# A change to a kernel

A Trainium2 kernel in Tile for eight cores. Each change is traced through the code before it is run; then its result is given, and at the end why.

## The inputs

From the reference program:

~~~python
D_MODEL = 1024
BATCH = 1
SEQ = 2048
DEPTH = 1
DELTA_HEAD_DIM = 128
DELTA_WIDTH = D_MODEL // 2
N_DELTA_HEADS = DELTA_WIDTH // DELTA_HEAD_DIM
SHORT_CONV = 5
CHUNK = 64
POOL_WINDOWS = (2, 4, 8, 16)
N_POOL_GROUPS = len(POOL_WINDOWS)
POOL_WIDTH = D_MODEL - DELTA_WIDTH
POOL_GROUP_DIM = POOL_WIDTH // N_POOL_GROUPS
MIX_WIDTH = DELTA_WIDTH + POOL_WIDTH
IN_COLS = 4 * DELTA_WIDTH + 4 * N_DELTA_HEADS + POOL_WIDTH
N_EXPERTS = 16
EC_CAPACITY = 2
EXPERT_FF = 2 * D_MODEL
RMS_EPS = 1e-6
kernel_name = 'hybrid_deltanet_pool_ecmoe_encoder'
_drawn_inputs = setup_float32
def setup_float32(seed: int = 0) -> dict:
    key = jax.random.key(0)
    ks = jax.random.split(key, 20)
    H = N_DELTA_HEADS
    nrm = lambda k, shape, fan_in: jax.random.normal(k, shape, jnp.float32) * (fan_in ** -0.5)
    gain = lambda k, shape: 1.0 + 0.02 * jax.random.normal(k, shape, jnp.float32)
    def dt_bias(k):
        dt = jnp.exp(jax.random.uniform(k, (DEPTH, H), jnp.float32, math.log(1e-3), math.log(1e-1)))
        return dt + jnp.log(-jnp.expm1(-dt))
    return {
        'x': jax.random.normal(ks[0], (BATCH, SEQ, D_MODEL), jnp.float32),
        'norm_mix_w': gain(ks[1], (DEPTH, D_MODEL)),
        'w_in': nrm(ks[2], (DEPTH, D_MODEL, IN_COLS), D_MODEL),
        'conv_w': nrm(ks[3], (DEPTH, SHORT_CONV, 3 * DELTA_WIDTH), SHORT_CONV),
        'a_log_fwd': jnp.log(jax.random.uniform(ks[4], (DEPTH, H), jnp.float32, 1.0, 16.0)),
        'dt_bias_fwd': dt_bias(ks[5]),
        'a_log_bwd': jnp.log(jax.random.uniform(ks[6], (DEPTH, H), jnp.float32, 1.0, 16.0)),
        'dt_bias_bwd': dt_bias(ks[7]),
        'head_norm_w': gain(ks[8], (DEPTH, DELTA_HEAD_DIM)),
        'pool_w': nrm(ks[9], (DEPTH, N_POOL_GROUPS, POOL_GROUP_DIM, POOL_GROUP_DIM), POOL_GROUP_DIM),
        'pool_scale': gain(ks[10], (DEPTH, POOL_WIDTH)),
        'w_out': nrm(ks[11], (DEPTH, MIX_WIDTH, D_MODEL), MIX_WIDTH),
        'norm_ffn_w': gain(ks[12], (DEPTH, D_MODEL)),
        'router_w': nrm(ks[13], (DEPTH, D_MODEL, N_EXPERTS), D_MODEL),
        'expert_w_gate': nrm(ks[14], (DEPTH, N_EXPERTS, D_MODEL, EXPERT_FF), D_MODEL),
        'expert_w_up': nrm(ks[15], (DEPTH, N_EXPERTS, D_MODEL, EXPERT_FF), D_MODEL),
        'expert_w_down': nrm(ks[16], (DEPTH, N_EXPERTS, EXPERT_FF, D_MODEL), EXPERT_FF),
        'norm_final_w': gain(ks[17], (D_MODEL,)),
    }
def setup_float32(seed=0):
    import zlib
    import numpy as np
    out = dict(_drawn_inputs(seed))
    spreads = {}
    factors = {'norm_mix_w': 3.033,
     'a_log_fwd': 3.184,
     'head_norm_w': 5.873,
     'pool_scale': 4.106,
     'norm_ffn_w': 4.433,
     'norm_final_w': 2.876}
    for name, (base, spread) in spreads.items():
        noise = np.random.default_rng([zlib.crc32(name.encode()), seed]).standard_normal(out[name].shape)
        drawn = base * np.exp(spread * noise) if base else spread * noise
        out[name] = __import__('jax').numpy.asarray(drawn.astype(out[name].dtype))
    for name, factor in factors.items():
        out[name] = (out[name] * factor).astype(out[name].dtype)
    return out
def setup_inputs():
    return {k: jnp.asarray(v).astype(jnp.bfloat16) for k, v in setup_float32(0).items()}
~~~

## The kernel

This version passes the check below. Parts that the changes do not touch are left out, as marked.

~~~python
import itertools
import numpy as np
from concourse import mybir, bass
from concourse.libnrt import PhysicalAddress, get_dma_mask_from_physical, logical_to_physical_core_id
BF = mybir.dt.bfloat16
F32 = mybir.dt.float32
H16 = mybir.dt.float16
U32 = mybir.dt.uint32
ALU = mybir.AluOpType
ACT = mybir.ActivationFunctionType
AX = mybir.AxisListType
C8 = ("core_a", "core_b", "hbm")
GROUPS = [list(range(8))]
EPS = 1e-6
OFFSET = 5
NSET = 3
STEPS = (2, -3, -8, -13, -18)
NWA, NWB = 4, 6
def input_shard_spec():
    w = (None, C8, None, None)
    return {"expert_w_gate": w, "expert_w_up": w, "expert_w_down": w}
def _consts():
    i = np.arange(128)
    row, col = i[:, None], i[None, :]
    lev = np.zeros((128, 7, 128), np.float32)
    for n, s in enumerate([1, 2, 4, 8, 16, 32, 64]):
        lev[:, n, :] = ((row // (2 * s)) == (col // (2 * s))) & ((row // s) % 2 == 1) & ((col // s) % 2 == 0)
    halo = np.ones((8, 16, 1), np.float32)
    halo[0, :8] = 0
    halo[7, 8:] = 0
    pw = np.zeros((3, 272, 4, 256), np.float32)
    for v, blk in enumerate((0, 1, 7)):
        for g, w in enumerate((2, 4, 8, 16)):
# ... lines 34 to 40 left out
    base = np.tile(256.0 * np.arange(8).reshape(8, 1, 1), (1, 128, 1))
    pos = np.zeros((128, 16, 2), np.float32)
    for c in range(16):
        pos[:, c, 0] = 2 * i + c % 2
        pos[:, c, 1] = c // 2
    rev = np.eye(128)[::-1]
    ij = np.concatenate([np.eye(128), rev], 1)
    misc = np.zeros((128, 256 + 128 + 32 + 896 + 256), np.float32)
    misc[:, 0:256] = np.arange(256)[None]
    misc[:, 256:384] = np.where(row < col, 0.0, -1.0)
    misc[:, 384:416] = pos.reshape(128, 32)
    misc[:, 416:1312] = lev.reshape(128, 896)
    misc[:, 1312:1568] = np.arange(256)[None] - 1000.0
    f = np.zeros((128, 4, 128), np.float32)
    f[:, 0] = rev
    f[:, 1] = row <= col
    f[:, 2] = np.where(col > row, 1e30, 0.0)
    sgn = np.tile(np.repeat([1.0, -1.0, 1.0, -1.0], 4)[None], (128, 1))
    f[:, 3, 0:16] = sgn
    return dict(ij=ij.astype(np.float16), cf=f.reshape(128, 512).astype(np.float32), halo=halo, base=base.astype(np.float32), pw=pw.astype(np.float16), misc=misc.astype(np.float16))
def kernel(tc, ins, outs):
    nc = tc.nc
    V, S, G, PE = nc.vector, nc.scalar, nc.gpsimd, nc.tensor
# ... lines 64 to 68 left out
    pw_d = nc.inline_tensor(cst["pw"], name="poolwin")
    misc_d = nc.inline_tensor(cst["misc"], name="miscc")
    hall_d = nc.dram_tensor("hall", [2048, 1024], H16)
    acc_d = nc.dram_tensor("acc", [2048, 1024], BF)
    pid = nc.partition_id()
    dirv = pid // 4
    with tc.sbuf_pool(name="sb", bufs=1) as sb, tc.psum_pool(name="ps", bufs=1) as ps:
        pool_u = tc.sbuf_pool(name="pu", bufs=1, side="right", reuse_waits="tile")
        su = pool_u.__enter__()
        pool_st = tc.sbuf_pool(name="pst", bufs=1, side="right", reuse_waits="tile")
        sst = pool_st.__enter__()
        pool_ab = tc.sbuf_pool(name="pab", bufs=1, reuse_waits="tile")
        sab = pool_ab.__enter__()
# ... lines 82 to 84 left out
        for lst, nm in ((Bz, "Bz"), (Zz, "Zz")):
            for j in range(NSET):
                lst.append(sst.tile([128, 6, 4, 128], H16, name=f"{nm}{j}"))
        S.preload_act_table_set("natural_log_exp_and_others")
        mh = sb.tile([128, 8], F32, name="mh")
        V.memset(mh[:], -0.5)
        epst = sb.tile([128, 1], F32, name="epst")
        V.memset(epst[:], EPS)
        def rsq(ap):
            G.tensor_tensor(out=ap, in0=ap, in1=mh[0:ap.shape[0], 0:ap.shape[1]], op=ALU.pow)
        def rsq_act(ap, n):
            S.activation(out=ap, in_=ap, func=ACT.Ln, scale=1.0 / n, bias=epst[0:ap.shape[0], :])
            S.activation(out=ap, in_=ap, func=ACT.Exp, scale=-0.5)
        def big(shape=(128, 512), dt=F32):
            return ps.tile(list(shape), dt, name="big", tag="big", bufs=5)
        x = ins["x"][0]
        xt = sb.tile([128, 2, 1024], BF, name="xt")
        xv = x[bass.ds(pid * 256, 256), :].rearrange("(i p) d -> p i d", p=128)
        xh = sa1.tile([16, 1024], BF, name="xh")
        ij = sb.tile([128, 256], H16, name="ij")
        ident, rev = ij[:, 0:128], ij[:, 128:256]
        vec = sb.tile([68, 128], BF, name="vec")
        hflag = sb.tile([16, 1], F32, name="hflag")
        nc.sync.dma_start(out=xt[:, 0, :], in_=xv[:, 0, :])
        nc.scalar.dma_start(out=ij[:], in_=ij_d[:, :])
        nc.sync.dma_start(out=xh[0:8, :], in_=x[bass.ds((pid * 256 + 2040) % 2048, 8), :])
        nc.sync.dma_start(out=xh[8:16, :], in_=x[bass.ds((pid * 256 + 256) % 2048, 8), :])
        nc.scalar.dma_start(out=vec[60:68, :], in_=ins["norm_mix_w"].rearrange("o (c p) -> (o c) p", p=128))
        nc.sync.dma_start(out=xt[:, 1, :], in_=xv[:, 1, :])
        nc.scalar.dma_start(out=vec[0:60, :], in_=ins["conv_w"][0].rearrange("s (c p) -> (s c) p", p=128))
        nc.scalar.dma_start(out=hflag[:], in_=halo_d[bass.ds(pid, 1), :, :].rearrange("o p f -> (o p) f"))
        alog = sa1.tile([128, 8], BF, name="alog")
        dtb = sa1.tile([128, 2, 2, 4], BF, name="dtb")
# ... lines 118 to 121 left out
        win = [(su if j >= 4 else sa1).tile([128, 8, n], BF, name=f"win{j}") for j, n in enumerate((512, 16, 512, 512, 512, 512))]
        wi = ins["w_in"][0].rearrange("(k p) c -> p k c", p=128)
        cols = (512, 2048, 1024, 0, 1536, 2064)
        for j, a in enumerate(cols):
            nc.sync.dma_start(out=win[j][:], in_=wi[:, :, a:a + win[j].shape[2]])
        wk, wab, wv, wq, wz, wu = win
        cf = sb.tile([128, 4, 128], F32, name="cf")
        G.dma_start(out=cf[:].rearrange("p a b -> p (a b)"), in_=cf_d[:, :])
        revf, trif = cf[:, 0, :], cf[:, 1, :]
        misc = sb.tile([128, 1568], H16, name="misc")
        G.dma_start(out=misc[:], in_=misc_d[:, :])
        iota, trm, pos, iom = misc[:, 0:256], misc[:, 256:384], misc[:, 384:416], misc[:, 1312:1568]
        lev = misc[:, 416:1312].rearrange("p (l s) -> p l s", l=7)
        base = sb.tile([128, 1], F32, name="base")
        G.dma_start(out=base[:], in_=base_d[bass.ds(pid, 1), :, :].rearrange("o p f -> (o p) f"))
        vec2 = sb.tile([13, 128], BF, name="vec2")
        G.dma_start(out=vec2[0:8, :], in_=ins["norm_ffn_w"].rearrange("o (c p) -> (o c) p", p=128))
        G.dma_start(out=vec2[8:9, :], in_=ins["head_norm_w"][:, :])
        G.dma_start(out=vec2[9:13, :], in_=ins["pool_scale"].rearrange("o (c p) -> (o c) p", p=128))
        rwt = sb.tile([128, 8, 16], BF, name="rwt")
        poolw = sb.tile([128, 4, 128], BF, name="poolw")
        pwin = su.tile([128, 3, 1024], H16, name="pwin")
        nc.sync.dma_start(out=poolw[:], in_=ins["pool_w"][0].rearrange("g c d -> c g d"))
        edge = (pid + 6) // 7 + pid // 7
        nc.sync.dma_start(out=pwin[:, 0:2, :], in_=pw_d[bass.ds(edge, 1), 0:256, :].rearrange("o (a p) f -> p (o a) f", p=128))
        nc.sync.dma_start(out=pwin[0:16, 2, :], in_=pw_d[bass.ds(edge, 1), 256:272, :].rearrange("o p f -> p (o f)"))
        nc.sync.dma_start(out=rwt[:], in_=ins["router_w"][0].rearrange("(k p) e -> p k e", p=128))
        ones_b = sb.tile([128, 128], H16, name="ones_b")
        V.memset(ones_b[:], 1.0)
        ones_f = sb.tile([128, 128], F32, name="ones_f")
        V.memset(ones_f[:], 1.0)
        ident_b = sb.tile([128, 128], BF, name="ident_b")
        maskb = sb.tile([128, 128], BF, name="maskb")
        G.tensor_copy(maskb[:], cf[:, 2, :])
        tri16 = sb.tile([128, 2, 128], H16, name="tri16")
        G.tensor_copy(tri16[:, 0], trif)
        G.tensor_scalar(out=tri16[:, 1], in0=trif, scalar1=-1.0, scalar2=None, op0=ALU.mult)
        def keep_warm(n):
            warm = big((128, 128))
            for j in range(n):
                PE.matmul(warm[:], lhsT=ones_b[:], rhs=ones_b[:], start=True, stop=True)
        E_ = mybir.EngineType
# ... lines 164 to 168 left out
        vecT = sb.tile([128, 68], F32, name="vecT")
        wmix = vecT[:, 60:68]
        diag = [(sa1 if w else sab).tile([128, 20, 128], H16, name=f"diag{w}") for w in range(3)]
        def diags(wch, eng):
            for h in range(4):
                for s in range(5):
                    j = 12 * s + 4 * wch + h
                    d = diag[wch][:, 4 * s + h, :]
                    e = eng[h]
                    if e is S:
                        S.mul(d, ident, vecT[:, j:j + 1])
                        continue
                    e.tensor_scalar(out=d, in0=ident, scalar1=vecT[:, j:j + 1], scalar2=None, op0=ALU.mult)
        junk = sb.tile([128, 1024], BF, name="junk")
        junk2 = sab.tile([128, 1024], BF, name="junk2")
        ss = sa1.tile([128, 4], F32, name="ss")
        V.memset(ss[:], 1.0)
        xn = sa1.tile([128, 2, 1024], H16, name="xn")
        xnh = sa1.tile([16, 1024], H16, name="xnh")
        xT = su.tile([128, 8, 272], H16, name="xT")
        S.activation(out=junk[:], in_=xt[:, 0, :], func=ACT.Square, accum_out=ss[:, 0:1])
        rsq_act(ss[:, 0:1], 1024)
        V.tensor_scalar(out=xn[:, 0, :], in0=xt[:, 0, :], scalar1=ss[:, 0:1], scalar2=None, op0=ALU.mult)
        V.scalar_tensor_tensor(out=junk2[:], in0=xt[:, 1, :], scalar=1.0, in1=xt[:, 1, :], op0=ALU.mult, op1=ALU.mult, accum_out=ss[:, 1:2])
# ... lines 193 to 197 left out
        S.activation(out=junk[0:16, :], in_=xh[:], func=ACT.Square, accum_out=ss[0:16, 2:3])
        rsq_act(ss[0:16, 2:3], 1024)
        xps = [big((128, 8, 128), H16) for i in range(3)]
        def norm_x(i):
            if i:
                V.tensor_scalar(out=xn[:, i, :], in0=xt[:, i, :], scalar1=ss[:, i:i + 1], scalar2=None, op0=ALU.mult)
            for k in range(8):
                PE.transpose(xps[i][:, k, :], xn[:, i, 128 * k:128 * k + 128], ident)
        def scale_x(i):
            V.tensor_tensor(out=xT[:, :, 8 + 128 * i:136 + 128 * i], in0=xps[i][:], in1=wmix.unsqueeze(2).broadcast_to([128, 8, 128]), op=ALU.mult)
# ... lines 208 to 211 left out
        V.tensor_tensor(out=ss[0:16, 2:3], in0=ss[0:16, 2:3], in1=hflag[:], op=ALU.mult)
# ... lines 213 to 219 left out
        V.tensor_tensor(out=xT[:, :, 0:8], in0=p[:, :, 0:8], in1=wmix.unsqueeze(2).broadcast_to([128, 8, 8]), op=ALU.mult)
        V.tensor_tensor(out=xT[:, :, 264:272], in0=p[:, :, 8:16], in1=wmix.unsqueeze(2).broadcast_to([128, 8, 8]), op=ALU.mult)
        keep_warm(6)
        Mg = sab.tile([128, 8, 2, 2], F32, name="Mg")
        nea = sa1.tile([128, 8], F32, name="nea")
        sp = sa1.tile([128, 3, 2, 16], F32, name="sp")
        gb = sa1.tile([128, 2, 2, 2, 4], F32, name="gb")
# ... lines 227 to 246 left out
        def gate_beta_rev():
            p = big((128, 2, 2, 4))
            PE.matmul(p[:], lhsT=revf, rhs=gb[:, :, 1], start=True, stop=True)
            for i in range(2):
                V.tensor_copy(Mg[:, 4:8, 1 - i].rearrange("p h w -> p w h"), p[:, i])
        Mk = sab.tile([128, 8, 2, 256], H16, name="Mk")
        Mq = sab.tile([128, 8, 2, 256], H16, name="Mq")
        pr = [(sa1 if w else sab).tile([128, 4, 260], H16, name=f"pr{w}") for w in range(3)]
        ssq = sab.tile([128, 2, 2, 4], F32, name="ssq")
        def proj(wch, w, hs):
            for h in hs:
                p = big((128, 260))
                for k in range(8):
                    PE.matmul(p[:], lhsT=w[:, k, 128 * h:128 * h + 128], rhs=xT[:, k, 6:266], start=(k == 0), stop=(k == 7))
                if h % 2:
                    S.copy(pr[wch][:, h, :], p[:])
                else:
                    V.tensor_copy(pr[wch][:, h, :], p[:])
        def conv(wch, i, out=None):
            p = big()
            for h in range(4):
                for s in range(5):
                    PE.matmul(p[:, 128 * h:128 * h + 128], lhsT=pr[wch][:, h, 128 * i + s:128 * i + s + 128], rhs=diag[wch][:, 4 * s + h, :], start=(s == 0), stop=(s == 4))
            if out is not None:
                S.activation(out=out, in_=p[:].rearrange("p (h d) -> p h d", h=4), func=ACT.Silu)
            return p
        def reverse(Mx, i, eng):
            p = big((128, 4, 128))
            PE.matmul(p[:], lhsT=rev, rhs=Mx[:, 0:4, i, 128:256], start=True, stop=True)
            if eng is S:
                S.copy(Mx[:, 4:8, 1 - i, 128:256], p[:])
            else:
                V.tensor_copy(Mx[:, 4:8, 1 - i, 128:256], p[:])
        sls = {}
        def conv_silu(wch, i):
            t = sab.tile([128, 4, 128], H16, name="sl", bufs=4)
            sls[wch, i] = t
            if wch:
                conv(wch, i, t[:])
                return
            p = conv(wch, i)
            th = sab.tile([128, 512], F32, name="th", bufs=2)
            S.activation(out=th[:], in_=p[:], func=ACT.Tanh, scale=0.5)
            V.scalar_tensor_tensor(out=t[:].rearrange("p h d -> p (h d)"), in0=th[:], scalar=1.0, in1=p[:], op0=ALU.add, op1=ALU.mult)
        def norms(wch):
            q = 1 if wch == 0 else 0
            for i in range(2):
                t = sls[wch, i]
                for h in range(4):
                    if q and h < 2:
                        S.activation(out=junk2[:, 128 * h:128 * h + 128], in_=t[:, h, :], func=ACT.Square, accum_out=ssq[:, q, i, h:h + 1])
                    else:
                        V.scalar_tensor_tensor(out=junk[:, 128 * h:128 * h + 128], in0=t[:, h, :], scalar=1.0, in1=t[:, h, :], op0=ALU.mult, op1=ALU.mult, accum_out=ssq[:, q, i, h:h + 1])
            sv = ssq[:, q].rearrange("p i h -> p (i h)")
            V.tensor_scalar(out=sv, in0=sv, scalar1=128.0 if q else 1.0, scalar2=512.0 * EPS if q else EPS, op0=ALU.mult, op1=ALU.add)
            rsq(sv)
        def scale_t(wch, Mx, tiles):
            q = 1 if wch == 0 else 0
            for i in tiles:
                if q:
                    qn = sab.tile([128, 4, 128], H16, name="qn", bufs=2)
                    dst = qn[:]
                else:
                    dst = Mx[:, 0:4, i, 128:256]
                for h in range(4):
                    if q and h > 1:
                        S.mul(dst[:, h, :], sls[wch, i][:, h, :], ssq[:, q, i, h:h + 1])
                    else:
                        V.tensor_scalar(out=dst[:, h, :], in0=sls[wch, i][:, h, :], scalar1=ssq[:, q, i, h:h + 1], scalar2=None, op0=ALU.mult)
                p, p2 = big((128, 4, 128)), big((128, 4, 128))
# ... lines 317 to 324 left out
        zs = sb.tile([128, 2, 512], H16, name="zs")
# ... lines 326 to 334 left out
        stk = sst.tile([128, 8, 512], H16, name="stk")
        stq = sst.tile([128, 8, 512], H16, name="stq")
        stg = sst.tile([128, 8, 4], F32, name="stg")
        def send(pairs):
            with tc.collective(replica_groups=GROUPS, shared_outs=[d[:] for d, _ in pairs], sems=len(pairs)) as cc:
                for (dst, src), sem in zip(pairs, cc.sems):
                    n = cc.remote_dma_broadcast_einops(dst[:], src[:].rearrange("p s i w -> p s (i w)"), remote_sem=sem, rearrange="R p S f -> S p R f")
                for (dst, src), sem in zip(pairs, cc.sems):
                    cc.wait_inc(sem, n, acquire=[dst[:]])
        send([(stg, Mg), (stk, Mk)])
        for j in range(1, NSET):
            for t in (Bz[j], Zz[j]):
                for h in range(2):
                    G.memset(t[:, 3 * h:3 * h + 3].rearrange("p l c s -> p (l c s)"), 0.0)
        slot_of = [dirv * (7 - 2 * b) + b if b < 4 else b - dirv * (2 * b - 7) for b in range(8)]
        for i in range(2):
            conv(2, i, Mq[:, 0:4, i, 128:256])
        S.preload_act_table_set("exp_and_others")
        proj(0, wq, range(2))
        G16 = sb.tile([128, 16, 2], F32, name="G16")
        for b in range(8):
            V.tensor_copy(G16[:, 2 * b:2 * b + 2, :].rearrange("p i w -> p (i w)"), stg[:].rearrange("p r f -> p (r f)")[:, bass.ds(slot_of[b] * 4, 4)])
        pg = ps.tile([128, 2, 16], F32, name="p4", tag="p4", bufs=2)
        PE.matmul(pg[:, 0, :], lhsT=trif, rhs=G16[:, :, 0], start=True, stop=True)
        PE.matmul(pg[:, 1, :], lhsT=ones_f[:], rhs=G16[:, :, 0], start=True, stop=True)
        ghl = sb.tile([128, 2, 16], H16, name="ghl")
        V.tensor_copy(ghl[:, 0, :], G16[:, :, 0])
        V.tensor_tensor(out=ghl[:, 1, :], in0=G16[:, :, 0], in1=ghl[:, 0, :], op=ALU.subtract)
        gg = sb.tile([128, 3, 16], F32, name="gg")
        V.tensor_copy(gg[:, 0, :], pg[:, 0, :])
        V.tensor_copy(gg[:, 2, :], pg[:, 1, :])
        V.tensor_tensor(out=gg[:, 1, :], in0=gg[:, 2, :], in1=gg[:, 0, :], op=ALU.subtract)
        bw = sb.tile([128, 2, 16], F32, name="bw")
        V.tensor_scalar(out=bw[:, 1, :], in0=G16[:, :, 1], scalar1=-1.0, scalar2=None, op0=ALU.mult)
        eg = sb.tile([128, 3, 16], F32, name="eg")
        S.activation(out=eg[:], in_=gg[:], func=ACT.Exp)
        proj(0, wq, (2, 3))
        eg16 = sb.tile([128, 16], H16, name="eg16")
        def rows(gi):
            prow = big((128, 4, 128))
            for c in range(4):
                n = 4 * gi + c
                for j in range(2):
                    PE.matmul(prow[:, c, :], lhsT=ghl[:, j, n:n + 1].broadcast_to([128, 128]), rhs=tri16[:, 0], start=(j == 0), stop=False)
                    PE.matmul(prow[:, c, :], lhsT=tri16[:, 1], rhs=ghl[:, j, n:n + 1].broadcast_to([128, 128]), start=False, stop=False)
                PE.matmul(prow[:, c, :], lhsT=ident_b[:], rhs=maskb[:], start=False, stop=True)
            E = sb.tile([128, 4, 128], H16, name="E", bufs=3)
            S.activation(out=E[:], in_=prow[:], func=ACT.Exp, scale=-1.0)
            return E
        Es = [rows(0)]
        Ks = []
        def fetch(gi):
            K = ks.tile([128, 4, 256], H16, name="K", bufs=4)
            for b in range(2):
                V.tensor_copy(K[:, 2 * b:2 * b + 2, :].rearrange("p i w -> p (i w)"), stk[:].rearrange("p r f -> p (r f)")[:, bass.ds(slot_of[2 * gi + b] * 512, 512)])
            Ks.append(K)
        ks = sst
        fetch(0)
        V.tensor_copy(eg16[:], eg[:, 0, :])
        V.tensor_tensor(out=bw[:, 0, :], in0=bw[:, 1, :], in1=eg[:, 0, :], op=ALU.mult)
        v2ps = big((128, 16), BF)
        PE.transpose(v2ps[:, 0:13], vec2[:, :], ident_b[0:13, 0:13])
        vecT2 = sb.tile([128, 13], F32, name="vecT2")
        V.tensor_copy(vecT2[:], v2ps[:, 0:13])
        wffn = vecT2[:, 0:8]
        whead = sb.tile([128, 1], F32, name="whead")
        V.tensor_scalar(out=whead[:], in0=vecT2[:, 8:9], scalar1=0.5, scalar2=None, op0=ALU.mult)
        wpool = vecT2[:, 9:13]
        ocT = sb.tile([128, 8, 256], H16, name="ocT")
        ut = su.tile([128, 3, 512], H16, name="ut")
        pd = su.tile([128, 4, 256], H16, name="pd")
        def p4():
            return ps.tile([128, 512], F32, name="p4", tag="p4", bufs=2)
        def zfill():
            for i in range(2):
                p = p4()
                for k in range(8):
                    PE.matmul(p[:], lhsT=xT[:, k, 8 + 128 * i:136 + 128 * i], rhs=wz[:, k, :], start=(k == 0), stop=(k == 7))
                    if k % 4 == 3:
                        yield
                zt_ = su.tile([128, 512], F32, name="zt_", bufs=1)
                S.activation(out=zt_[:], in_=p[:], func=ACT.Tanh, scale=0.5)
                V.scalar_tensor_tensor(out=zs[:, i, :], in0=zt_[:], scalar=1.0, in1=p[:], op0=ALU.add, op1=ALU.mult)
        def filler():
            for j in range(2):
                p = p4()
                for k in range(8):
                    PE.matmul(p[:], lhsT=xT[:, k, 128 * j:128 * j + 128], rhs=wu[:, k, :], start=(k == 0), stop=(k == 7))
                    if k % 4 == 3:
                        yield
                S.copy(ut[:, j, :], p[:])
            p = p4()
            for g in range(4):
                for k in range(8):
                    PE.matmul(p[:, 16 * g:16 * g + 16], lhsT=wu[:, k, 128 * g:128 * g + 128], rhs=xT[:, k, 256:272], start=(k == 0), stop=(k == 7))
            uh = su.tile([128, 64], H16, name="uh")
            V.tensor_copy(uh[:], p[:, 0:64])
            yield
            p = ps.tile([128, 512], H16, name="p4", tag="p4", bufs=2)
            for g in range(4):
                PE.transpose(p[0:16, 128 * g:128 * g + 128], uh[:, 16 * g:16 * g + 16], ident)
            S.copy(ut[0:16, 2, :], p[0:16, :])
            yield
            for h in range(2):
                p = p4()
                for g in (2 * h, 2 * h + 1):
                    for j in range(3):
                        m = 128 if j < 2 else 16
                        PE.matmul(p[:, 256 * (g % 2):256 * (g % 2) + 256], lhsT=ut[0:m, j, 128 * g:128 * g + 128], rhs=pwin[0:m, j, 256 * g:256 * g + 256], start=(j == 0), stop=(j == 2))
                yield
                S.copy(pd[:, 2 * h:2 * h + 2, :], p[:].rearrange("p (g t) -> p g t", g=2))
            for h in range(2):
                p = p4()
                for g in (2 * h, 2 * h + 1):
                    PE.matmul(p[:, 256 * (g % 2):256 * (g % 2) + 256], lhsT=poolw[:, g, :], rhs=pd[:, g, :], start=True, stop=True)
                yield
                for g in (2 * h, 2 * h + 1):
                    V.tensor_scalar(out=ocT[:, 4 + g, :], in0=p[:, 256 * (g % 2):256 * (g % 2) + 256], scalar1=wpool[:, g:g + 1], scalar2=None, op0=ALU.mult)
# ... lines 453 to 465 left out
        def load_w(after=None):
            j = len(wtile)
            if j < 24:
                if (j + 2) % (NWA + NWB) < NWA:
                    t = left["sw"].tile([128, 4096], BF, name="wt", tag="wt", bufs=NWA)
                else:
                    t = sw2.tile([128, 4096], BF, name="wt2", tag="wt2", bufs=NWB)
                k = 8 if j % 12 < 8 else 4
                tv = t[:].rearrange("p (k f) -> p k f", k=k)
                for h in range(2):
                    ld = nc.sync.dma_start(out=tv[:, k // 2 * h:k // 2 * (h + 1)], in_=wsrc[j][:, k // 2 * h:k // 2 * (h + 1)])
                    if after is not None:
                        tc.add_manual_dep(ld.ins, after.ins.name, mybir.DependencyInfo(mybir.DependencyClass.Sync, mybir.DependencyReason.DATA), reason="messages first")
                wtile.append(t)
        left = {}
        def btail():
            conv_silu(0, 0)
            conv_silu(0, 1)
            yield
            norms(0)
            yield
            reverse(Mq, 0, S)
            reverse(Mq, 1, S)
            yield
            yield
            scale_t(0, Mq, [0])
            yield
            scale_t(0, Mq, [1])
            send([(stq, Mq)])
            pool_ab.__exit__(None, None, None)
            left["w"] = tc.sbuf_pool(name="pw", bufs=1, reuse_waits="tile")
            left["sw"] = sw = left["w"].__enter__()
            for j in range(2):
                wout.append(sw.tile([128, 4, 1024], BF, name="wt", tag="wt", bufs=NWA))
            for gi in range(4):
                t = sc.tile([128, 4, 256], H16, name=f"Qg{gi}")
                for b in range(2):
                    if gi == 0:
                        continue
                    nc.sync.dma_start(out=t[:, 2 * b:2 * b + 2, :].rearrange("p i w -> p (i w)"), in_=stq[:].rearrange("p r f -> p (r f)")[:, bass.ds(slot_of[2 * gi + b] * 512, 512)])
                Qg.append(t)
            for j in range(2):
                nc.sync.dma_start(out=wout[j][:], in_=ins["w_out"][0, 512 * j:512 * j + 512].rearrange("(k p) c -> p k c", p=128))
            zt = sw.tile([128, 1024], BF, name="zt")
            G.memset(zt[:], 0.0)
            nc.sync.dma_start(out=acc_d[:, :].rearrange("(a p) d -> p a d", p=128), in_=zt[:].unsqueeze(1).broadcast_to([128, 16, 1024]))
            for j in range(NWA - 2):
                load_w()
        o_all = sb.tile([128, 8, 256], H16, name="o_all")
        def half(ap, l, odd):
            return ap.rearrange("p c (b two s) -> p c b two s", two=2, s=2 ** l)[:, :, :, odd, :]
        res = {}
        def group(gi):
            if gi:
                Es.append(rows(gi))
                yield
            E = Es[gi]
            Bs, Zs = Bz[gi % NSET], Zz[gi % NSET]
            n0 = 4 * gi
            if gi:
                fetch(gi)
            K = Ks[gi]
            kt = lambda c: K[:, c, 0:128]
            kk_ = lambda c: K[:, c, 128:256]
            pkk = big((128, 4, 128))
            for c in range(4):
                PE.matmul(pkk[:, c, :], lhsT=kt(c), rhs=kt(c), start=True, stop=True)
            if gi:
                yield
            L = sc.tile([128, 4, 128], H16, name="L", bufs=3)
# ... lines 536 to 538 left out
            T = sc.tile([128, 4, 128], H16, name="T", bufs=4)
            V.tensor_tensor(out=T[:], in0=L[:], in1=lev[:, 0:1, :].broadcast_to([128, 4, 128]), op=ALU.mult)
            V.tensor_tensor(out=T[:], in0=T[:], in1=ident.unsqueeze(1).broadcast_to([128, 4, 128]), op=ALU.add)
            def mask(l):
                (V if l < 4 else G).tensor_tensor(out=half(Bs[:, l - 1], l, 0), in0=half(L[:], l, 0), in1=half(lev[:, l:l + 1, :], l, 0).broadcast_to([128, 4, 64 >> l, 2 ** l]), op=ALU.mult)
# ... lines 544 to 547 left out
            TT = sc.tile([128, 4, 128], H16, name="TT", bufs=4)
# ... lines 549 to 553 left out
            for l in range(1, 7):
                B, Z = Bs[:, l - 1], Zs[:, l - 1]
# ... lines 556 to 564 left out
                if l < 6:
# ... lines 566 to 578 left out
                    if l == 1:
                        kd = sc.tile([128, 4, 128], H16, name="kd", bufs=4)
                        for c in range(4):
                            G.tensor_scalar(out=kd[:, c, :], in0=kk_(c), scalar1=eg[:, 1, n0 + c:n0 + c + 1], scalar2=None, op0=ALU.mult)
                    if l == 2:
                        kw = sc.tile([128, 4, 128], H16, name="kw", bufs=2)
                        for c in range(4):
                            S.mul(kw[:, c, :], kk_(c), bw[:, 0, n0 + c:n0 + c + 1])
                    if l == 3:
# ... lines 588 to 590 left out
                        et = sc.tile([128, 4, 128], H16, name="et", bufs=2)
                        S.copy(et[:], pet[:])
                    if l == 4:
                        Q = Qg[gi]
# ... lines 595 to 600 left out
                        ER = sc.tile([128, 4, 128], H16, name="ER", bufs=2)
                        S.copy(ER[:], per[:])
                        vb = sc.tile([128, 4, 128], H16, name="vb", bufs=4)
                        for c in range(4):
                            G.tensor_scalar(out=vb[:, c, :], in0=Q[:, c, 128:256], scalar1=G16[:, n0 + c, 1:2], scalar2=None, op0=ALU.mult)
                    if l == 5:
# ... lines 607 to 609 left out
                        A = sc.tile([128, 4, 128], H16, name="A", bufs=4)
                        V.tensor_tensor(out=A[:], in0=pqk[:], in1=et[:], op=ALU.mult)
                        qe = sc.tile([128, 4, 128], H16, name="qe", bufs=4)
# ... lines 613 to 622 left out
            wT = sc.tile([128, 4, 128], H16, name="wT", bufs=4)
            S.copy(wT[:], pw[:])
            res[gi] = (TT, wT, kd, vb, A, qe)
        def scan():
            S_b = S_f = None
            for n in range(16):
                gi, c = n // 4, n % 4
                while gi not in res:
                    yield False
                TT, wT, kd, vb, A, qe = res[gi]
                first = n == 0
                p4 = ps.tile([128, 2, 128], F32, name="p4", tag="p4", bufs=2)
                po = ps.tile([128, 128], F32, name="po", tag="po", bufs=1)[:]
                pv, pS = (p4[:, j, :] for j in range(2))
                PE.matmul(pv, lhsT=TT[:, c, :], rhs=vb[:, c, :], start=True, stop=first)
                if not first:
                    PE.matmul(pv, lhsT=wT[:, c, :], rhs=S_b[:], start=False, stop=True)
                    PE.matmul(po, lhsT=qe[:, c, :], rhs=S_b[:], start=True, stop=False)
                vn = sc.tile([128, 128], H16, name="vn", bufs=2)
                S.copy(vn[:], pv)
                yield True
                PE.matmul(pS, lhsT=kd[:, c, :], rhs=vn[:], start=True, stop=True)
                PE.matmul(po, lhsT=A[:, c, :], rhs=vn[:], start=first, stop=True)
                if n < 15:
                    Sn_b = sc.tile([128, 128], H16, name="S_b", bufs=2)
                    Sn_f = sc.tile([128, 128], F32, name="S_f", bufs=2)
                    for t in (Sn_b, Sn_f):
                        if first:
                            V.tensor_copy(t[:], pS)
                        else:
                            V.scalar_tensor_tensor(out=t[:], in0=S_f[:], scalar=eg[:, 2, n:n + 1], in1=pS, op0=ALU.mult, op1=ALU.add)
                dst = o_all[:].rearrange("p r f -> p (r f)")[:, bass.ds(slot_of[n // 2] * 256 + 128 * (n % 2), 128)]
                S.copy(dst, po)
                S_b, S_f = Sn_b, Sn_f
                yield True
        pws = {}
        def late():
            for i in range(2):
                for dh in range(2):
                    p = big()
                    pws[i, dh] = p
                    PE.matmul(p[:], lhsT=ident_b[:], rhs=xt[:, i, 512 * dh:512 * dh + 512], start=True, stop=False)
                    yield
                    for k in range(4, 8):
                        PE.matmul(p[:], lhsT=ocT[:, k, 128 * i:128 * i + 128], rhs=wout[1][:, k - 4, 512 * dh:512 * dh + 512], start=False, stop=False)
                        yield
        live, sg, fl, lt, rnd, nxt = [], scan(), itertools.chain(btail(), filler(), zfill()), late(), 0, 0
        done = False
        while not done:
            if nxt < 4 and rnd >= OFFSET * nxt:
                live.append(group(nxt))
                nxt += 1
            done = next(sg, None) is None
            for g_ in list(live):
                if g_ is not live[0] and g_ is live[-1]:
                    done = next(sg, None) is None
                try:
                    next(g_)
                except StopIteration:
                    live.remove(g_)
            keep_warm(2 if rnd > 7 else 4)
            next(fl, None)
            if nxt == 4 and not live:
                next(lt, None)
            rnd += 1
        for _ in fl:
            pass
        S.preload_act_table_set("natural_log_exp_and_others")
        for _ in lt:
            pass
        pool_c.__exit__(None, None, None)
# ... lines 694 to 701 left out
        oo = sc.tile([128, 8, 256], H16, name="oo")
# ... lines 703 to 706 left out
        hn = sh_.tile([128, 2, 1024], H16, name="hn")
        hs = sh_.tile([128, 4], F32, name="hs")
        wrow = sc.tile([128, 1024], BF, name="wrow")
        nc.gpsimd.dma_start(out=wrow[:], in_=ins["norm_ffn_w"][0:1, :].partition_broadcast(128))
        stp = sh_.tile([128, 5, 32], F32, name="stp")
        for j in range(5):
            V.tensor_scalar(out=stp[:, j, :], in0=iota[:, 1:33], scalar1=2.0 ** STEPS[j], scalar2=None, op0=ALU.mult)
        rwf = sc.tile([128, 8, 16], F32, name="rwf")
        rws = sc.tile([128, 2, 8, 16], BF, name="rws")
        V.tensor_tensor(out=rwf[:], in0=rwt[:], in1=wffn.unsqueeze(2).broadcast_to([128, 8, 16]), op=ALU.mult)
        V.tensor_copy(rws[:, 0], rwf[:])
        V.tensor_tensor(out=rws[:, 1], in0=rwf[:], in1=rws[:, 0], op=ALU.subtract)
        zero = sc.tile([128, 32], H16, name="zero")
        V.memset(zero[:], 0.0)
        lo = sc.tile([128, 2], F32, name="lo")
        V.memset(lo[:], -104.0)
        r8 = sc.tile([128, 2, 4], F32, name="r8")
        pos_ = []
        for i in range(2):
            p = ps.tile([128, 4, 128], F32, name="p4", tag="p4", bufs=2)
# ... lines 727 to 730 left out
        h16 = sh_.tile([128, 2, 1024], H16, name="h16")
        h16w = sc.tile([128, 2, 1024], H16, name="h16w")
        hT = sc.tile([128, 8, 256], H16, name="hT")
        lg = sc.tile([128, 2, 16], F32, name="lg")
        mx = sb.tile([128, 4], F32, name="mx")
        lp = sc.tile([128, 8, 2, 2], F32, name="lp")
        ogs, pts = [], []
        ogs = []
        for i in range(2):
# ... lines 740 to 742 left out
            og = sc.tile([128, 4, 128], H16, name="og", bufs=2)
# ... lines 744 to 749 left out
        def oturn(i):
            pt = ps.tile([128, 4, 128], H16, name="po", tag="po", bufs=1) if i == 0 else ps.tile([128, 4, 128], H16, name="p4", tag="p4", bufs=2)
            for h in range(4):
                PE.transpose(pt[:, h, :], ogs[i][:, h, :], ident)
            S.mul(ocT[:, 0:4, 128 * i:128 * i + 128], pt[:], whead[:])
        def wo(i, dh):
            p = pws[i, dh]
            for k in range(4):
                PE.matmul(p[:], lhsT=ocT[:, k, 128 * i:128 * i + 128], rhs=wout[0][:, k, 512 * dh:512 * dh + 512], start=False, stop=(k == 3))
            if dh:
                V.tensor_copy(h16[:, i, 512:1024], p[:])
            else:
                S.copy(h16[:, i, 0:512], p[:])
        def hturn(i):
            pt = ps.tile([128, 8, 128], H16, name="p4", tag="p4", bufs=2)
            for k in range(8):
                PE.transpose(pt[:, k, :], h16[:, i, 128 * k:128 * k + 128], ident)
            V.tensor_copy(hT[:, :, 128 * i:128 * i + 128], pt[:])
        def hsum(i):
            S.activation(out=junk[:], in_=h16[:, i, :], func=ACT.Square, accum_out=hs[:, i:i + 1])
            rsq_act(hs[:, i:i + 1], 1024)
        def logits(i):
            pl = big((128, 16))
            for k in range(8):
                for j in range(2):
                    PE.matmul(pl[:, 0:16], lhsT=hT[:, k, 128 * i:128 * i + 128], rhs=rws[:, j, k, :], start=(k + j == 0), stop=(k + j == 8))
            V.tensor_scalar(out=lg[:, i, :], in0=pl[:, 0:16], scalar1=hs[:, i:i + 1], scalar2=None, op0=ALU.mult)
            V.tensor_reduce(out=mx[:, i:i + 1], in_=lg[:, i, :], axis=AX.X, op=ALU.max)
            V.tensor_scalar(out=lg[:, i, :], in0=lg[:, i, :], scalar1=mx[:, i:i + 1], scalar2=None, op0=ALU.subtract)
            le = sc.tile([128, 16], F32, name="le", bufs=2)
            S.activation(out=le[:], in_=lg[:, i, :], func=ACT.Exp, accum_out=mx[:, 2 + i:3 + i])
            S.activation(out=mx[:, 2 + i:3 + i], in_=mx[:, 2 + i:3 + i], func=ACT.Ln)
        def logp(i):
            V.tensor_scalar(out=lp[:, :, i, :], in0=lg[:, i, :].rearrange("p (s e) -> p s e", e=2), scalar1=mx[:, 2 + i:3 + i], scalar2=-104.0, op0=ALU.subtract, op1=ALU.max)
# ... lines 784 to 790 left out
        V.tensor_tensor(out=h16w[:, 0, :], in0=h16[:, 0, :], in1=wrow[:], op=ALU.mult)
# ... lines 792 to 799 left out
        V.tensor_tensor(out=h16w[:, 1, :], in0=h16[:, 1, :], in1=wrow[:], op=ALU.mult)
        for i in range(2):
            S.mul(hn[:, i, :], h16w[:, i, :], hs[:, i:i + 1])
        LP = sb.tile([128, 8, 4], F32, name="LP")
# ... lines 804 to 813 left out
        gp = sc.tile([128, 2, 16], F32, name="gp")
        S.activation(out=gp[:], in_=Lc.rearrange("p c e -> p e c"), func=ACT.Exp)
        vals = sc.tile([128, 2, 16, 4], H16, name="vals")
# ... lines 817 to 819 left out
        G.tensor_tensor(out=vals[:, :, :, 3], in0=gp[:], in1=vals[:, :, :, 2], op=ALU.subtract)
        ge = sc.tile([128, 2, 31], F32, name="ge")
        js = sc.tile([128, 2], F32, name="js")
        cmps, cnts = {}, {}
        def compare(rnd, e):
            t = sc.tile([128, 16, 31], H16, name=f"cmp{e}")
            V.scalar_tensor_tensor(out=t[:], in0=Lc[:, :, e].unsqueeze(2).broadcast_to([128, 16, 31]), scalar=lo[:, e:e + 1], in1=stp[:, rnd, 0:31].unsqueeze(1).broadcast_to([128, 16, 31]), op0=ALU.subtract, op1=ALU.is_ge)
            p = big((128, 31))
            for c in range(16):
                PE.matmul(p[:], lhsT=ones_b[:], rhs=t[:, c, :], start=(c == 0), stop=(c == 15))
            cnts[e] = p
        def refine(rnd, e):
            last = V.scalar_tensor_tensor(out=ge[:, e], in0=cnts[e][:], scalar=255.5, in1=ones_f[:, 0:31], op0=ALU.is_ge, op1=ALU.mult, accum_out=js[:, e:e + 1])
            V.scalar_tensor_tensor(out=lo[:, e:e + 1], in0=js[:, e:e + 1], scalar=2.0 ** STEPS[rnd], in1=lo[:, e:e + 1], op0=ALU.mult, op1=ALU.add)
            return last
        mm = sc.tile([128, 2, 2, 16], H16, name="mm")
        cum = sc.tile([128, 2, 32], H16, name="cum")
        sel = sc.tile([128, 2, 2, 16], H16, name="sel")
        slot = sc.tile([128, 2, 16], F32, name="slot")
        idx = sb.tile([128, 4], U32, name="idx")
        gate = sb.tile([128, 4], F32, name="gate")
        tid = sb.tile([128, 2], F32, name="tid")
        tall = sb.tile([128, 8, 2], F32, name="tall")
        def mark(e):
            for a, v in ((0, 2.0 ** STEPS[-1]), (1, 0.0)):
                V.tensor_scalar(out=mm[:, e, a], in0=Lc[:, :, e], scalar1=lo[:, e:e + 1], scalar2=v, op0=ALU.subtract, op1=ALU.is_ge)
            V.tensor_tensor(out=mm[:, e, 1], in0=mm[:, e, 1], in1=mm[:, e, 0], op=ALU.subtract)
            mf = mm[:, e].rearrange("p a c -> p (a c)")
            V.tensor_tensor_scan(out=cum[:, e], data0=mf, data1=zero[:], initial=0.0, op0=ALU.add, op1=ALU.add)
            p = big((128, 32))
            PE.matmul(p[:], lhsT=trm, rhs=mf, start=True, stop=False)
            PE.matmul(p[:], lhsT=ones_b[:], rhs=cum[:, e], start=False, stop=True)
            V.scalar_tensor_tensor(out=sel[:, e].rearrange("p a c -> p (a c)"), in0=p[:], scalar=-1000.0, in1=mf, op0=ALU.add, op1=ALU.mult)
            V.tensor_tensor(out=slot[:, e], in0=sel[:, e, 0], in1=sel[:, e, 1], op=ALU.add)
        xts = []
        def choose(e):
            oh = sc.tile([128, 16, 256], H16, name="oh", bufs=2)
            far = sc.tile([128, 2, 256], BF, name="far")
# ... lines 858 to 865 left out
            iv = sc.tile([128, 2, 4], F32, name="iv", bufs=2)
# ... lines 867 to 878 left out
        def gather(e):
            for s in range(2):
                t = sh_.tile([128, 1024], H16, name="xs", bufs=2)
                G.indirect_dma_start(out=t[:], out_offset=None, in_=hall_d[:, :], in_offset=bass.IndirectOffsetOnAxis(ap=idx[:, 2 * e + s:2 * e + s + 1], axis=0))
                xs[e, s] = t
        def turn(e):
            xsT = sh_.tile([128, 8, 256], H16, name="xsT", bufs=2)
            for s in range(2):
                pt = big((128, 8, 128), H16)
                for k in range(8):
                    PE.transpose(pt[:, k, :], xs[e, s][:, 128 * k:128 * k + 128], ident)
                V.tensor_copy(xsT[:, :, 128 * s:128 * s + 128], pt[:])
            xts.append(xsT)
        for e in range(2):
            compare(0, e)
        for rnd in range(5):
# ... lines 895 to 918 left out
        wfin = se.tile([128, 1024], BF, name="wfin")
        nc.scalar.dma_start(out=wfin[:], in_=ins["norm_final_w"][None, :].partition_broadcast(128))
        for e in range(2):
            xsT = xts[e]
            hh = se.tile([128, 16, 256], BF, name="hh", bufs=1)
            for f4 in range(4):
                wg = wtile[12 * e + 2 * f4][:].rearrange("p (k f) -> p k f", k=8)
                wu = wtile[12 * e + 2 * f4 + 1][:].rearrange("p (k f) -> p k f", k=8)
                for fo in range(4):
# ... lines 928 to 934 left out
                    sg = se.tile([128, 256], BF, name="sg", bufs=2)
# ... lines 936 to 943 left out
            for s in range(2):
                y = se.tile([128, 1024], BF, name="y", bufs=1)
# ... lines 946 to 953 left out
            mo = se.tile([128, 2048], BF, name="mo")
# ... lines 955 to 959 left out
        V.tensor_scalar(out=tall[:], in0=tall[:], scalar1=base[:], scalar2=None, op0=ALU.subtract)
        mine = se.tile([128, 8, 2, 256], BF, name="mine")
# ... lines 962 to 967 left out
        h_t = se.tile([128, 2, 1024], F32, name="h_t")
        yp = [se.tile([128, 512], BF, name=f"yp{j}") for j in range(4)]
        ya = [se.tile([128, 8, 512], BF, name=f"ya{j}") for j in range(4)]
# ... lines 971 to 987 left out
        fin = [sf.tile([128, 7, 512], BF, name=f"fin{j}") for j in range(4)]
        fo_ = se.tile([128, 2, 1024], BF, name="fo")
        sq = se.tile([128, 2, 2], F32, name="sq")
        pcs = {}
        def pick(i, dh, ss_):
            if (i, dh) not in pcs:
                pcs[i, dh] = big()
            p = pcs[i, dh]
            for s in ss_:
                for r in range(8):
                    PE.matmul(p[:], lhsT=mine[:, r, s, 128 * i:128 * i + 128], rhs=ya[2 * dh + s][:, r, :], start=(s + r == 0), stop=(s + r == 8))
            if 1 not in ss_:
                return
            hv_ = h_t[:, i, 512 * dh:512 * dh + 512]
            V.tensor_tensor(out=hv_, in0=p[:], in1=hv_, op=ALU.add)
            S.activation(out=junk[:, 0:512], in_=hv_, func=ACT.Square, accum_out=sq[:, i, dh:dh + 1])
        def finish(i):
            V.tensor_tensor(out=sq[:, i, 0:1], in0=sq[:, i, 0:1], in1=sq[:, i, 1:2], op=ALU.add)
            rsq_act(sq[:, i, 0:1], 1024)
            for d in range(2):
                V.scalar_tensor_tensor(out=fo_[:, i, 512 * d:512 * d + 512], in0=h_t[:, i, 512 * d:512 * d + 512], scalar=sq[:, i, 0:1], in1=wfin[:, 512 * d:512 * d + 512], op0=ALU.mult, op1=ALU.mult)
# ... lines 1009 to 1042 left out
~~~

## The check

Each version is built for the chip and then run in the instruction-level simulator with its race detector on. The run must end, and the outputs must be finite and agree with the reference within bounds. A version can fail by a data race, a semaphore race, a deadlock, NaN or inf, wrong values, a read of memory that it has not written, or a refusal by the build. The simulator fills memory that was never written with NaN and refuses most reads of bytes that still belong to an earlier tile. Tile gives a tile its slot at its first write; tiles of one tag take their slots in the order in which the code first writes them, while other ready work may be reordered; a deadlock over slots is found when the kernel is built.

## Change 1, to the kernel above

~~~diff
--- before.py
+++ after.py
@@ -45,12 +45,13 @@
         pos[:, c, 1] = c // 2
     rev = np.eye(128)[::-1]
     ij = np.concatenate([np.eye(128), rev], 1)
-    misc = np.zeros((128, 256 + 128 + 32 + 896 + 256), np.float32)
+    misc = np.zeros((128, 1584), np.float32)
     misc[:, 0:256] = np.arange(256)[None]
     misc[:, 256:384] = np.where(row < col, 0.0, -1.0)
     misc[:, 384:416] = pos.reshape(128, 32)
     misc[:, 416:1312] = lev.reshape(128, 896)
     misc[:, 1312:1568] = np.arange(256)[None] - 1000.0
+    misc[:, 1568:1584] = row % 32 == np.arange(16)[None]
     f = np.zeros((128, 4, 128), np.float32)
     f[:, 0] = rev
     f[:, 1] = row <= col
@@ -128,7 +129,7 @@
         cf = sb.tile([128, 4, 128], F32, name="cf")
         G.dma_start(out=cf[:].rearrange("p a b -> p (a b)"), in_=cf_d[:, :])
         revf, trif = cf[:, 0, :], cf[:, 1, :]
-        misc = sb.tile([128, 1568], H16, name="misc")
+        misc = sb.tile([128, 1584], H16, name="misc")
         G.dma_start(out=misc[:], in_=misc_d[:, :])
         iota, trm, pos, iom = misc[:, 0:256], misc[:, 256:384], misc[:, 384:416], misc[:, 1312:1568]
         lev = misc[:, 416:1312].rearrange("p (l s) -> p l s", l=7)
@@ -285,7 +286,7 @@
                 conv(wch, i, t[:])
                 return
             p = conv(wch, i)
-            th = sab.tile([128, 512], F32, name="th", bufs=2)
+            th = sab.tile([128, 512], F32, name="th", bufs=1)
             S.activation(out=th[:], in_=p[:], func=ACT.Tanh, scale=0.5)
             V.scalar_tensor_tensor(out=t[:].rearrange("p h d -> p (h d)"), in0=th[:], scalar=1.0, in1=p[:], op0=ALU.add, op1=ALU.mult)
         def norms(wch):
@@ -372,12 +373,15 @@
         eg16 = sb.tile([128, 16], H16, name="eg16")
         def rows(gi):
             prow = big((128, 4, 128))
-            for c in range(4):
-                n = 4 * gi + c
-                for j in range(2):
-                    PE.matmul(prow[:, c, :], lhsT=ghl[:, j, n:n + 1].broadcast_to([128, 128]), rhs=tri16[:, 0], start=(j == 0), stop=False)
-                    PE.matmul(prow[:, c, :], lhsT=tri16[:, 1], rhs=ghl[:, j, n:n + 1].broadcast_to([128, 128]), start=False, stop=False)
-                PE.matmul(prow[:, c, :], lhsT=ident_b[:], rhs=maskb[:], start=False, stop=True)
+            if gi:
+                PE.matmul(prow[:], lhsT=Lx[:], rhs=Rx[:, 4 * gi - 4:4 * gi, :], start=True, stop=False)
+                PE.matmul(prow[:], lhsT=ident_b[:], rhs=maskb[:].unsqueeze(1).broadcast_to([128, 4, 128]), start=False, stop=True)
+            else:
+                for c in range(4):
+                    for j in range(2):
+                        PE.matmul(prow[:, c, :], lhsT=ghl[:, j, c:c + 1].broadcast_to([128, 128]), rhs=tri16[:, 0], start=(j == 0), stop=False)
+                        PE.matmul(prow[:, c, :], lhsT=tri16[:, 1], rhs=ghl[:, j, c:c + 1].broadcast_to([128, 128]), start=False, stop=False)
+                    PE.matmul(prow[:, c, :], lhsT=ident_b[:], rhs=maskb[:], start=False, stop=True)
             E = sb.tile([128, 4, 128], H16, name="E", bufs=3)
             S.activation(out=E[:], in_=prow[:], func=ACT.Exp, scale=-1.0)
             return E
@@ -477,12 +481,33 @@
                     if after is not None:
                         tc.add_manual_dep(ld.ins, after.ins.name, mybir.DependencyInfo(mybir.DependencyClass.Sync, mybir.DependencyReason.DATA), reason="messages first")
                 wtile.append(t)
+        Gz = sst.tile([128, 4, 32], F32, name="Gz")
+        V.memset(Gz[:], 0.0)
+        Hh = sst.tile([128, 2, 128], H16, name="Hh")
+        Lx = sst.tile([128, 128], H16, name="Lx")
+        V.memset(Lx[0:64, :], 1.0)
+        Rx = sst.tile([128, 12, 128], H16, name="Rx")
+        ind = misc[:, 1572:1584]
+        def gc_rows():
+            V.tensor_copy(Gz[:, :, 0:16], G16[:, :, 0].unsqueeze(1).broadcast_to([128, 4, 16]))
+            gT = big((128, 128))
+            PE.matmul(gT[:], lhsT=Gz[:].rearrange("p a b -> p (a b)"), rhs=trif, start=True, stop=True)
+            V.tensor_copy(Hh[:, 0], gT[:])
+            V.tensor_tensor(out=Hh[:, 1], in0=gT[:], in1=Hh[:, 0], op=ALU.subtract)
+            for j in range(2):
+                a = 64 + 32 * j
+                S.mul(Lx[a:a + 32, :], Hh[a:a + 32, j], -1.0)
+            G.tensor_copy(Rx[64:128], ind[64:128].unsqueeze(2).broadcast_to([64, 12, 128]))
+            for j in range(2):
+                a = 32 * j
+                G.tensor_tensor(out=Rx[a:a + 32], in0=Hh[a:a + 32, j:j + 1].broadcast_to([32, 12, 128]), in1=ind[a:a + 32].unsqueeze(2).broadcast_to([32, 12, 128]), op=ALU.mult)
         left = {}
         def btail():
             conv_silu(0, 0)
             conv_silu(0, 1)
             yield
             norms(0)
+            gc_rows()
             yield
             reverse(Mq, 0, S)
             reverse(Mq, 1, S)
@@ -506,9 +531,10 @@
                 Qg.append(t)
             for j in range(2):
                 nc.sync.dma_start(out=wout[j][:], in_=ins["w_out"][0, 512 * j:512 * j + 512].rearrange("(k p) c -> p k c", p=128))
-            zt = sw.tile([128, 1024], BF, name="zt")
+            zt = sw.tile([128, 512], BF, name="zt")
             G.memset(zt[:], 0.0)
-            nc.sync.dma_start(out=acc_d[:, :].rearrange("(a p) d -> p a d", p=128), in_=zt[:].unsqueeze(1).broadcast_to([128, 16, 1024]))
+            for h in range(2):
+                nc.sync.dma_start(out=acc_d[:, 512 * h:512 * h + 512].rearrange("(a p) d -> p a d", p=128), in_=zt[:].unsqueeze(1).broadcast_to([128, 16, 512]))
             for j in range(NWA - 2):
                 load_w()
         o_all = sb.tile([128, 8, 256], H16, name="o_all")
@@ -666,7 +692,8 @@
                     for k in range(4, 8):
                         PE.matmul(p[:], lhsT=ocT[:, k, 128 * i:128 * i + 128], rhs=wout[1][:, k - 4, 512 * dh:512 * dh + 512], start=False, stop=False)
                         yield
-        live, sg, fl, lt, rnd, nxt = [], scan(), itertools.chain(btail(), filler(), zfill()), late(), 0, 0
+        bt = btail()
+        live, sg, fl, lt, rnd, nxt = [], scan(), itertools.chain(filler(), zfill()), late(), 0, 0
         done = False
         while not done:
             if nxt < 4 and rnd >= OFFSET * nxt:
@@ -680,8 +707,9 @@
                     next(g_)
                 except StopIteration:
                     live.remove(g_)
-            keep_warm(2 if rnd > 7 else 4)
-            next(fl, None)
+            next(bt, None)
+            if next(fl, 0) == 0:
+                keep_warm(2)
             if nxt == 4 and not live:
                 next(lt, None)
             rnd += 1
~~~

### Trace

1. The hunks in order.
 - `_consts`: `misc` widens from 1568 to 1584 columns. The new columns 1568:1584 hold `row % 32 == arange(16)`.
 - The `misc` tile grows by 32 bytes.
 - `th` goes from two slots to one (`sab`, 2048 bytes fewer).
 - `rows(gi)`: for gi > 0, two 512-column matmuls into one `big` bank replace the per-chunk matmuls, reading `Lx`, `Rx`, `ident_b` and `maskb`.
 - New `sst` tiles: `Gz` 512, `Hh` 512, `Lx` 256, `Rx` 3072 bytes. `gc_rows` fills them and takes one `big` bank.
 - `btail` calls `gc_rows()` after `norms(0)`.
 - `zt` halves to 512 columns, and two DMAs zero `acc_d`.
 - `btail` leaves the chain. It and `filler` now advance in the same round.
 - `keep_warm(2)` runs only once `fl` is exhausted.

2. Is `Lx`/`Rx` written before `rows(1)`? The `btail` segments are: round 0 `conv_silu`, round 1 `norms(0)` and `gc_rows()`, round 2 `reverse`, round 3 empty, round 4 `scale_t` tile 0, round 5 `scale_t` tile 1, `send` and the rest. With `OFFSET = 5`, group 1 starts in round 5, and its first act is `Es.append(rows(gi))`. The writes are traced in round 1, so Tile sees a true read after write. `rows(0)` uses the old branch. Every partition of both tiles is covered: `Lx` 0:64 by the memset, 64:96 and 96:128 by `S.mul`; `Rx` 0:32 and 32:64 by the products, 64:128 by the copy. `Hh` is full on 128 partitions, and the `Gz` columns 16:32 are zeroed by `V.memset(Gz[:], 0.0)`. Closed.

3. Are the indices right? `ind = misc[:, 1572:1584]` is columns 4 to 15 of the indicator. Entry r is one where partition mod 32 is 4 + r. Group 1 takes `Rx[:, 0:4]`, chunks 4 to 7; group 3 takes `Rx[:, 8:12]`, chunks 12 to 15. `gT[32a+n, s]` is the sum over t ≤ s of g for chunk n, the cumulative gate gc. In exact arithmetic the first matmul gives hi(gc[s]) + lo(gc[s]) − hi(gc[i]) − lo(gc[i]), because partitions 0:64 carry ones against gated rows and 64:128 carry negated rows against the indicator. The old matmuls gave gc[s] − gc[i]. The algebra agrees, and the mask is added as before.

4. Are the operands legal? `prow` is 4×128 fp32, exactly 2 KiB, the one-bank limit the Trainium skill gives on its PSUM page. `start=True` on the first matmul covers all 512 columns, and the second accumulates over the same ones. Subtracting `Hh` from `gT` has one PSUM input. The gpsimd operations touch only SBUF. Partition starts are 0, 32, 64 and 96, with 32 or 64 partitions. No refusal shows.

5. Can the value range of `Hh` hold gc? This changes more than the algebra. The old `ghl` held g per token in fp16 as hi and lo, and the sum over 128 tokens formed in fp32 PSUM. The new `V.tensor_copy(Hh[:, 0], gT[:])` puts the 128-token sum itself into fp16, whose largest finite value is 65504.

6. How large is gc? The inputs scale `a_log_fwd` by 3.184, so exp(a_log) for a draw u in 1 to 16 is u^3.184: about 910 at 8.5, 2700 at 12, 6800 at 16. `norm_mix_w` carries 3.033, so the gate projection has a spread near 3. `dt_bias` lies between about −6.9 and −2.3. The softplus of such a variable averages roughly 0.03 to 0.55. Overflow needs A times the chunk mean above 65504/128, about 512. At u = 12 a mean of 0.19 suffices; at u = 15 about 0.09. Four forward heads are drawn and each has 16 chunks, so one chunk above the limit is more likely than not. Individual tokens stay smaller, so the old `ghl` could pass. Part of the gate code is left out, and whether it clamps g is not visible.

7. What follows an overflow? `Hh[:, 0]` becomes −inf, and `Hh[:, 1] = gT − Hh[:, 0]` becomes +inf. The product with `ind` then has inf × 0, a NaN in `Rx` for every other chunk column. The matmul contracts over all 128 partitions, so even an overflow in chunk 0 poisons groups 1 to 3. `E` becomes NaN and reaches `L` or `A`. No line after `gT` limits the values.

8. If gc stays below 65504, is it precise enough? The hi step near 32768 is 32, the residual at most 16, and its fp16 step about 2^-7 or less. The exponent error stays around 0.004 to 0.008, and the diagonal cancels exactly. This would be tolerable.

9. Do the interleaved generators deadlock over slots? `filler` now spans rounds 0 to 10 and `zfill` follows, in the order they had before. The `p4` tag is shared with `scan`, which takes nothing until `res[0]` exists, so overlap shrinks. `pg` is consumed by the `gg` copies. `filler` touches `su` and `sb` tiles, not `sab`, so `pool_ab.__exit__` in round 5 takes nothing from it. `wpool`, `pwin`, `poolw` and `xT` are written before the loop. `late` starts after round 15, when `ocT[:, 4:8]` is done. The left-out parts of `group` stay unexamined.

10. The `th` slot: the second Tanh waits for the vector read of the first, which waits only on the first Tanh and its own bank. No cycle. `next(fl, 0) == 0` is false on a yielded None and true at the end, as meant. `zt` is fully zeroed, and the two DMAs cover columns 0:512 and 512:1024 of all 2048 rows.

11. Space: `sst` grows 4352 and `misc` 32 bytes, while `sab` falls by 2048 and the later left pool by 1024. The total cannot be formed with the `sc` and exit lines left out.

12. Weighing: ordering, shapes and slots close. The one open fault is the fp16 range of the cumulative gate. It depends on data rather than schedule, and the scaled `a_log_fwd` makes it likely. The forecast is inf in `Hh`, then NaN through `Rx`, unless left-out gate lines bound g or the drawn heads are mild.

Verdict before the run: it produces NaN or inf (chance of passing: 42 in 100).

### Result

The version produced NaN or inf.

~~~text
concourse.bass_interp.WorkerFailure: Worker process crashed during simulation: 2 (exit code 1)
Worker 2 raised bass_rust.NonfiniteError: Hh_762 has 348 nonfinite elements, 8.49609375%
~~~

## Trying a fix

Steps 5 to 7 found this fault. Worker 2 names `Hh`, and its 348 nonfinite elements are 8.49609375% of 4096, the size of one 32-partition by 128-column block. A clamp on `gT` or `Hh` would erase decay between later tokens; a power-of-two scale, undone before the exponential, keeps it.

~~~diff
--- before.py
+++ after.py
@@ -384,5 +384,5 @@
                     PE.matmul(prow[:, c, :], lhsT=ident_b[:], rhs=maskb[:], start=False, stop=True)
             E = sb.tile([128, 4, 128], H16, name="E", bufs=3)
-            S.activation(out=E[:], in_=prow[:], func=ACT.Exp, scale=-1.0)
+            S.activation(out=E[:], in_=prow[:], func=ACT.Exp, scale=-128.0 if gi else -1.0)
             return E
         Es = [rows(0)]
@@ -490,5 +490,5 @@
         ind = misc[:, 1572:1584]
         def gc_rows():
-            V.tensor_copy(Gz[:, :, 0:16], G16[:, :, 0].unsqueeze(1).broadcast_to([128, 4, 16]))
+            V.tensor_scalar(out=Gz[:, :, 0:16], in0=G16[:, :, 0].unsqueeze(1).broadcast_to([128, 4, 16]), scalar1=1.0 / 128.0, scalar2=None, op0=ALU.mult)
             gT = big((128, 128))
             PE.matmul(gT[:], lhsT=Gz[:].rearrange("p a b -> p (a b)"), rhs=trif, start=True, stop=True)
~~~

Each gate fitted fp16 in `ghl`, so a sum of 128 divided by 128 fits too. The scale -128 restores groups 1 to 3, and the mask reaches only 1.28e32 in fp32. `rows(0)` keeps its scale. No space or tile is added. The smallest fp16 step becomes 2^-17 of gc, which is harmless; near a gc of 200000 the exponent may err by about 0.03. That precision, or a fault hidden in left-out lines, is the remaining risk. Chance of passing: 84 in 100.

The patched version passed the check.

The passing run bears out the fp16 range as the fault: with 1/128 in `Gz` and -128 in `Exp`, `Hh` stays finite and the outputs agree, though the version was not run on a chip. The patch cures the fault and keeps the whole change. It gives up only a little absolute precision of small residuals. The error near a gc of 200000 was an estimate that no run measured.

## Why change 1 failed

An fp32 sum narrowed to fp16 must stay within 65504 as a whole sum, whatever its terms are. The rule comes from the H16 dtype of `Hh` and the failing run. Before the change `ghl` narrowed only the gate of each token, and the sum over the chunk formed in fp32 PSUM.

On a chip the arithmetic would do harm as well: infinity times a zero of `ind` is NaN in `Rx`, and the matmul carries it into `prow` and `E` (not run).

The trace in hindsight. The forecast was right. Steps 5 to 7 decided it, and their limit of 65504 and mean of about 512 per token hold. Recounted: `Gz`, `Hh`, `Lx` and `Rx` total 4352 bytes, `gc_rows` falls in round 1, and 16^3.184 is about 6800. Step 6 rested on left-out gate lines and on a guess at the drawn heads; the result settles that nothing bounds g enough. The NaN through `Rx` and `E` in step 7 was not run, since the checker stopped at `Hh`. No second fault was named, and the patched version shows none.

To carry over. When a change stores in fp16 a sum that was formed in fp32 PSUM, bound the whole sum against 65504 with the scaled inputs, not the single term.
